# A change to a kernel

A Trainium2 kernel in Tile. Each change is traced through the code before it is run; then its result is given, and at the end why.

## The inputs

From the reference program:

~~~python
D_MODEL = 1024
BATCH = 1
SEQ = 1024
DEPTH = 1
ML_HEADS = 4
ML_HEAD_DIM = 256
ML_W = ML_HEADS * ML_HEAD_DIM
ML_CHUNK = 64
SC_W = D_MODEL
CONV_K = 3
SB_HEADS = 16
SB_HEAD_DIM = 64
SB_W = SB_HEADS * SB_HEAD_DIM
SB_BLOCK = 128
N_BRANCH = 3
D_FF = 4 * D_MODEL
EPS = 1e-6
SPLIT_SIZES = (ML_W, ML_W, ML_W, ML_W, ML_HEADS, ML_HEADS,
               SC_W, SC_W, SC_W,
               SB_W, SB_W, SB_W,
               D_MODEL, D_MODEL, D_MODEL)
N_IN = sum(SPLIT_SIZES)
kernel_name = "hybrid_mlstm_shortconv_stickbreaking_block"
_drawn_inputs = setup_inputs
def setup_inputs(seed: int = 0) -> dict:
    key = jax.random.key(seed)
    ks = jax.random.split(key, 16)
    nrm = jax.random.normal
    x = nrm(ks[0], (BATCH, SEQ, D_MODEL), jnp.float32)
    norm_mix_g = 1.0 + 0.02 * nrm(ks[1], (DEPTH, D_MODEL), jnp.float32)
    w_in = nrm(ks[2], (DEPTH, D_MODEL, N_IN), jnp.float32) * D_MODEL ** -0.5
    b_if = jnp.concatenate([
        0.1 * nrm(ks[3], (DEPTH, ML_HEADS), jnp.float32),
        jnp.linspace(3.0, 6.0, ML_HEADS, dtype=jnp.float32)[None, :]
        + 0.1 * nrm(ks[4], (DEPTH, ML_HEADS), jnp.float32)], axis=-1)
    ml_norm_g = 1.0 + 0.02 * nrm(ks[5], (DEPTH, ML_W), jnp.float32)
    conv_w = nrm(ks[6], (DEPTH, CONV_K, SC_W), jnp.float32) * CONV_K ** -0.5
    w_ml_proj = nrm(ks[7], (DEPTH, ML_W, D_MODEL), jnp.float32) * ML_W ** -0.5
    w_sc_proj = nrm(ks[8], (DEPTH, SC_W, D_MODEL), jnp.float32) * SC_W ** -0.5
    w_sb_proj = nrm(ks[9], (DEPTH, SB_W, D_MODEL), jnp.float32) * SB_W ** -0.5
    w_out = nrm(ks[10], (DEPTH, D_MODEL, D_MODEL), jnp.float32) * D_MODEL ** -0.5
    norm_mlp_g = 1.0 + 0.02 * nrm(ks[11], (DEPTH, D_MODEL), jnp.float32)
    w_up = nrm(ks[12], (DEPTH, D_MODEL, D_FF), jnp.float32) * D_MODEL ** -0.5
    w_down = nrm(ks[13], (DEPTH, D_FF, D_MODEL), jnp.float32) * D_FF ** -0.5
    norm_final_g = 1.0 + 0.02 * nrm(ks[14], (D_MODEL,), jnp.float32)
    return {"x": x, "norm_mix_g": norm_mix_g, "w_in": w_in, "b_if": b_if,
            "ml_norm_g": ml_norm_g, "conv_w": conv_w, "w_ml_proj": w_ml_proj,
            "w_sc_proj": w_sc_proj, "w_sb_proj": w_sb_proj, "w_out": w_out,
            "norm_mlp_g": norm_mlp_g, "w_up": w_up, "w_down": w_down,
            "norm_final_g": norm_final_g}
def setup_inputs(seed=0):
    import zlib
    import numpy as np
    out = dict(_drawn_inputs(seed))
    spreads = {}
    factors = {'ml_norm_g': 6.076, 'norm_mlp_g': 3.568, 'norm_final_g': 2.872}
    for name, (base, spread) in spreads.items():
        noise = np.random.default_rng([zlib.crc32(name.encode()), seed]).standard_normal(out[name].shape)
        drawn = base * np.exp(spread * noise) if base else spread * noise
        out[name] = __import__('jax').numpy.asarray(drawn.astype(out[name].dtype))
    for name, factor in factors.items():
        out[name] = (out[name] * factor).astype(out[name].dtype)
    return out
~~~

## The kernel

This version passes the check below. Parts that the changes do not touch are left out, as marked.

~~~python
from collections import deque
from contextlib import ExitStack
import concourse.bass as bass
import concourse.tile as tile
from concourse import mybir
from concourse.masks import make_identity
from concourse._compat import with_exitstack
F32 = mybir.dt.float32
F32R = mybir.dt.float32r
AF = mybir.ActivationFunctionType
ALU = mybir.AluOpType
PSUM = bass.MemoryType.PSUM
DRAM = bass.MemoryType.DRAM
P = 128
S = 1024
D = 1024
KO = D // P
FF = 4096
EPS = 1e-6
GW = 516
WW = 1056
WP = WW // 2
C_Q, C_K, C_V, C_O = 0, 1024, 2048, 3072
C_SCB, C_SCC, C_SCU = 4104, 5128, 6152
C_SBQ, C_SBK, C_SBV = 7176, 8200, 9224
C_GML, C_GSC, C_GSB = 10248, 11272, 12296
N_R, N_F = 64, 23
N_RAW, N_HI, N_LO, N_SM = 2, 5, 5, 160
GROUPS = ((0, 1), (2, 3), (4, 5, 6, 7))
AHEAD = 2000
NSC = 4
# ... lines 32 to 50 left out
):
    nc = tc.nc
    x, out = x[0], out[0]
    w_in, w_out, w_up, w_down = w_in[0], w_out[0], w_up[0], w_down[0]
    w_ml_proj, w_sc_proj, w_sb_proj = w_ml_proj[0], w_sc_proj[0], w_sb_proj[0]
    cp = ctx.enter_context(tc.tile_pool(name="cp", bufs=1))
    pp = ctx.enter_context(tc.tile_pool(name="pp", bufs=1, space=PSUM))
    dr = ctx.enter_context(tc.tile_pool(name="dr", bufs=1, space=DRAM))
    owner = {}
    class Ring:
        def __init__(self, tiles, tag):
            self.tag, self.tiles = tag, list(tiles)
            self.free = deque(tiles)
            for t in tiles:
                owner[id(t)] = self
        def get(self):
            assert self.free, self.tag
            return self.free.popleft()
        def carve(self, tag, n):
            return Ring([self.get() for _ in range(n)], tag)
        def absorb(self, *rings):
            for r in rings:
                for t in r.tiles:
                    owner[id(t)] = self
                self.free.extend(r.free)
    def free(*ts):
        for t in ts:
            owner[id(t)].free.append(t)
    def ring(pool, tag, n, shape, dt):
        return Ring([pool.tile(shape, dt, tag=f"{tag}{i}", name=f"{tag}{i}") for i in range(n)], tag)
    ring_r = ring(cp, "gr", N_R, [P, GW], F32R)
    ring_f = ring(cp, "gf", N_F, [P, GW], F32)
    ring_wr = ring(cp, "wr", N_RAW, [P, WW], F32)
# ... lines 84 to 87 left out
    def g(name):
        return rings[name].get()
    def plan(base, **counts):
        for n, c in counts.items():
            rings[n] = base.carve(n, c)
    def unplan(base, *names):
        base.absorb(*[rings.pop(n) for n in names])
    smalls = cp.tile([P, N_SM], F32, tag="smalls", name="smalls")
    small_at = [0]
    def small(n=1):
        o = small_at[0] if small_at[0] + n <= N_SM else 0
        small_at[0] = o + n
        return smalls[:, o:o + n]
    def f32(ap):
        return ap.bitcast(F32)
    mm = nc.tensor.matmul
    def mm3(ps, lh, ll, rh, rl, start, stop, chain=False):
        mm(ps, lh, rh, start=start, stop=False, skip_group_check=chain)
        mm(ps, lh, rl, start=False, stop=False, skip_group_check=chain)
        mm(ps, ll, rh, start=False, stop=stop, skip_group_check=chain)
    def split(hi, lo, src, scale=None):
        if scale is None:
            nc.scalar.activation(hi, src, AF.Copy)
            nc.vector.tensor_tensor(lo, src, f32(hi), ALU.subtract)
        else:
            nc.scalar.activation(hi, src, AF.Copy, scale=scale)
            nc.vector.scalar_tensor_tensor(lo, src, scale, f32(hi), ALU.mult, ALU.subtract)
    def load_split(src, k, parts):
        raw = ring_wr.get()
        n = k * src.shape[-1]
        dst = raw[:, :n]
        nc.sync.dma_start(dst if k == 1 else dst.rearrange("p (k c) -> p k c", k=k), src)
        w = n // len(parts)
        for i, (hi, lo) in enumerate(parts):
            split(hi[:, :w], lo[:, :w], raw[:, i * w:(i + 1) * w])
        free(raw)
    def load_w(w, k0, k, c0, n, kp):
        parts = [(ring_wh.get(), ring_wl.get()) for _ in range(k // kp)]
        load_split(w[k0 * P:(k0 + k) * P, c0:c0 + n].rearrange("(k p) c -> p k c", p=P), k, parts)
        return parts
# ... lines 128 to 142 left out
    def dense_ws(w, c0, rhs, evac):
        for _ in steps_ws(w, c0, rhs, evac):
            pass
    def steps_as(c0, n, evac, order=range(8), parts=None, need=None):
        for tt in order:
            yield need
# ... lines 149 to 161 left out
    def dense_as(*a, **k):
        for _ in steps_as(*a, **k):
            pass
    ident = cp.tile([P, P], F32, tag="ident", name="ident")
    make_identity(nc, ident)
    gmix = cp.tile([P, KO], F32, tag="gmix", name="gmix")
    gml = cp.tile([P, KO], F32, tag="gml", name="gml")
    cw = cp.tile([P, 3, KO], F32, tag="cw", name="cw")
    bif = cp.tile([P, 8], F32, tag="bif", name="bif")
    mhalf = cp.tile([P, 4], F32, tag="mhalf", name="mhalf")
    one_c = cp.tile([P, 1], F32, tag="one_c", name="one_c")
    nc.vector.memset(mhalf, -0.5)
    nc.vector.memset(one_c, 1.0)
    def rstd_of(dst, ssq, n, w=1):
        ms = small(4)
        nc.vector.tensor_scalar(ms[:, :w], ssq, 1.0 / n, EPS, ALU.mult, ALU.add)
        nc.gpsimd.tensor_tensor(dst, ms[:, :w], mhalf[:, :w], ALU.pow)
    plan(banks, tp=2)
    hT = [[None, None] for _ in range(KO)]
    xs = [None] * 8
    def load_x(tt):
        xs[tt] = [ring_f.get(), ring_f.get()]
        for c in range(2):
            eng = nc.scalar if c and tt == 0 else nc.sync
            eng.dma_start(xs[tt][c][:, :512], x[tt * P:(tt + 1) * P, c * 512:(c + 1) * 512])
# ... lines 187 to 200 left out
        for tt in grp:
# ... lines 202 to 229 left out
        for tt in grp:
            free(*xs[tt])
    yml_d = [dr.tile([P, S], F32, tag=f"yml{i}", name=f"yml{i}") for i in range(8)]
    ysc_d = [dr.tile([P, S], F32, tag=f"ysc{i}", name=f"ysc{i}") for i in range(8)]
    ysb_d = [dr.tile([P, S], F32, tag=f"ysb{i}", name=f"ysb{i}") for i in range(8)]
    mb_d = [dr.tile([4, 512], F32, tag=f"mb{i}", name=f"mb{i}") for i in range(2)]
    dec_d = dr.tile([4, 4], F32, tag="decd", name="decd")
    colq = cp.tile([P, 8, 4, 4], F32, tag="colq", name="colq")
    decb = cp.tile([P, 4, 4], F32, tag="decb", name="decb")
    gcol = cp.tile([P, 8, 8], F32, tag="gcol", name="gcol")
# ... lines 240 to 287 left out
        def ev_o(tt, ps):
            if tt % 2 == 0:
                st["e"][tt // 2] = g("e")
            e = st["e"][tt // 2][:, (tt % 2) * 256:(tt % 2 + 1) * 256]
            if h == 3:
                nc.vector.tensor_tensor(gcol[:, tt, :], ps[:, 256:264], bif, ALU.add)
            nc.vector.tensor_scalar(e, ps[:, 0:256], -1.0, 87.0, ALU.mult, ALU.min)
            nc.scalar.activation(e, e, AF.Exp)
# ... lines 296 to 298 left out
        def ev_q(j):
            def f(th, ps):
                hi, lo = g("q"), g("q")
                split(hi[:, :512], lo[:, :512], ps)
                st["q"][j][th] = (hi, lo)
            return f
        def ev_k(j):
            def f(th, ps):
                k = g("k32")
                hi, lo = g("k"), g("k")
                nc.scalar.activation(k[:, :512], ps, AF.Copy, scale=0.0625)
                split(hi[:, :512], lo[:, :512], k[:, :512])
                st["k"][j][th] = (hi, lo)
                st["k32"][j][th] = k
            return f
        def ev_v(tt, ps):
            v = g("v")
            split(v[:, 0:256], v[:, 258:514], ps[:, :256])
            nc.gpsimd.memset(f32(v[:, 256:257]), 1.0)
            nc.gpsimd.memset(f32(v[:, 257:258]), 0.0)
            nc.gpsimd.memset(f32(v[:, 514:516]), 0.0)
            st["v"][tt] = v
# ... lines 321 to 447 left out
        def ev(tt, ps):
            v = g("V")
            v4 = v[:, 0:512].rearrange("p (a b d) -> p a b d", a=2, b=4)
            p4 = ps[:, 0:256].rearrange("p (a b d) -> p a b d", a=2, b=2)
            split(v4[:, :, 0::3, :], v4[:, :, 1:3, :], p4)
            vt[tt] = v
        def whole(f):
            next(f)
            yield "V", 8
            yield from f
        return vt, whole(steps_as(C_SBV + j4 * 256, 256, ev, range(7, -1, -1)))
    def sb_qk(p):
        Q = [[None, None], [None, None]]
        T = [[None, None] for _ in range(4)]
        A, B, r = slice(0, 64), slice(64, 128), slice(0, 512)
        def cp(dst, src):
            nc.sync.dma_start(f32(dst), f32(src))
        def ev_q(th, ps):
            a, b, lo = g("Q"), g("Q"), g("Q")
            split(a[:, r], lo[:, r], ps)
            cp(b[B, r], lo[B, r])
            cp(b[A, r], a[B, r])
            cp(a[B, r], lo[A, r])
            free(lo)
            Q[0][th], Q[1][th] = a, b
        def ev_k(th, ps):
            t1, t2, t3, t4 = [g("T") for i in range(4)]
            split(t1[:, r], t3[:, r], ps)
            for s, d in ((t1, t2), (t3, t4)):
                cp(d[A, r], s[B, r])
                cp(d[B, r], s[B, r])
            for s in (t1, t3):
                cp(s[B, r], s[A, r])
            for i, t in enumerate((t1, t2, t3, t4)):
                T[i][th] = t
# ... lines 483 to 561 left out
    BANK = (0, 2, 0, 1, 0, 1, 0)
    FIRST = (True, True, False, True, False, False, False)
    ORDER = (0, 3, 2, 1, 4, 5, 6)
    def move(src, dst, n=None):
        ts = [src.free.popleft() for _ in range(len(src.free) if n is None else n)]
        for t in ts:
            owner[id(t)] = dst
        dst.tiles.extend(ts)
        dst.free.extend(ts)
        return ts
    def pool_tt(dst, a, b, op):
        nc.gpsimd.tensor_tensor(dst[:, :512], a[:, :512], b[:, :512], op)
    def left(get, a11, a12, a21, a22):
        s1, s2, s3, s4 = [get() for _ in range(4)]
        pool_tt(s1, a21, a22, ALU.add)
        pool_tt(s2, s1, a11, ALU.subtract)
        pool_tt(s3, a11, a21, ALU.subtract)
        pool_tt(s4, a12, s2, ALU.subtract)
        return (a11, a12, s2, s1, s3, s4, a22), (s1, s2, s3, s4)
    def right(get, b11, b12, b21, b22):
        t1, t2, t3, t4 = [get() for _ in range(4)]
        pool_tt(t1, b12, b11, ALU.subtract)
        pool_tt(t2, b22, t1, ALU.subtract)
        pool_tt(t3, b22, b12, ALU.subtract)
        pool_tt(t4, b21, t2, ALU.subtract)
        return (b11, b21, t2, t1, t3, b22, t4), (t1, t2, t3, t4)
    def blocks_load(w, c0, get):
        a = [[None, None], [None, None]]
        for k in range(2):
            for n in range(2):
                q = get()
                a[n][k] = q
                nc.sync.dma_start(q[:, :512].rearrange("p (k c) -> p k c", k=4),
                                  w[k * 512:(k + 1) * 512, c0 + n * P:c0 + (n + 1) * P]
                                  .rearrange("(k p) c -> p k c", p=P))
        return a
    def w_part(wts, src):
        wh, wl = wts.get(), wts.get()
        split(wh[:, :512], wl[:, :512], src[:, :512])
        return wh, wl
    t_d = [[dr.tile([P, 512], F32, tag=f"td{i}_{k}", name=f"td{i}_{k}") for k in range(4)] for i in range(4)]
    def sums_h(k, ring):
        b11, b12, b21, b22 = [ring.get() for _ in range(4)]
        for t, (hi, lo) in zip((b11, b12, b21, b22), (hT[k][0], hT[k][1], hT[4 + k][0], hT[4 + k][1])):
            pool_tt(t, f32(hi), f32(lo), ALU.add)
        for i, (d, p, q) in enumerate(((b11, b12, b11), (b12, b22, b12), (b22, b22, b11), (b21, b21, b22))):
            pool_tt(d, p, q, ALU.subtract)
            nc.sync.dma_start(t_d[i][k], d[:, :512])
        free(b11, b12, b21, b22)
    def sc_unit(ct):
        cs, zs = [None, None], [None, None]
        def ev_c(th, ps):
            cs[th] = g("sc")
            nc.scalar.activation(cs[th][:, :512], ps, AF.Copy)
        def ev_u(th, ps):
            z = g("sc")
            zs[th] = z
            if th == 0:
                nc.gpsimd.memset(z[:, 0:2], 0.0)
            else:
                nc.gpsimd.tensor_copy(z[:, 0:2], zs[0][:, 512:514])
            nc.vector.tensor_tensor(z[:, 2:514], cs[th][:, :512], ps, ALU.mult)
            t = cs[th]
            nc.vector.tensor_scalar(t[:, :512], z[:, 2:514], cw[:, 2, ct:ct + 1], None, ALU.mult)
            nc.vector.scalar_tensor_tensor(t[:, :512], z[:, 1:513], cw[:, 1, ct:ct + 1], t[:, :512], ALU.mult, ALU.add)
            nc.vector.scalar_tensor_tensor(t[:, :512], z[:, 0:512], cw[:, 0, ct:ct + 1], t[:, :512], ALU.mult, ALU.add)
            if th == 1:
                free(*zs)
        def ev_b(th, ps):
            t = cs[th]
            nc.vector.tensor_tensor(t[:, :512], t[:, :512], ps, ALU.mult)
            nc.sync.dma_start(ysc_d[ct][:, th * 512:(th + 1) * 512], t[:, :512])
            free(t)
        return [(C_SCC + ct * P, ev_c), (C_SCU + ct * P, ev_u), (C_SCB + ct * P, ev_b)]
    def free_all(a):
        for r in a:
            for hl in r:
                free(*hl)
    merged = [[None, None] for _ in range(KO)]
    mhl = [[None, None] for _ in range(KO)]
    sg_d = [[[dr.tile([P, 512], F32, tag=f"sg{b}_{i}_{t}", name=f"sg{b}_{i}_{t}") for t in range(2)] for i in range(KO)]
            for b in range(3)]
    plan(banks, acc=2, z=2, av=2)
    plan(ring_r, q=8, k=8, v=8, ph=4, ks=2, C=2)
    plan(ring_f, e=4, k32=4, nmb=2, C32=1, ft=8, sc=4)
    for h in (3, 0, 1, 2):
        st = ml_proj(h)
        with tc.high_priority(offset=AHEAD):
            ml_attn(h, st)
        sums_h(h, rings["sc"])
    unplan(ring_r, "q", "k", "v", "ph", "ks", "C")
    unplan(ring_f, "e", "k32", "nmb", "C32", "ft")
    plan(ring_r, Q=6, T=10, V=8, ah=8)
    plan(ring_f, u=6, be=10, yo=2, avt=1)
    conv = [u for ct in range(NSC) for u in sc_unit(ct)]
    fill = []
    def step():
        for f in fill:
            if (f[1] is None or len(rings[f[1][0]].free) >= f[1][1]) and len(ring_wh.free) >= f[2]:
                f[1] = next(f[0], False)
                f[2] = f[3]
                if f[1] is False:
                    fill.remove(f)
                return True
        return False
    def add(*gens, parts=2, later=0):
        for f in gens:
            fill.append([f, next(f), parts, later])
    def chain(units):
        for c0, ev in units:
            yield from steps_ws(w_in, c0, hT, ev)
    def gate_block(ct):
        def ev_g(th, ps):
            t = g("sc")
            nc.scalar.activation(t[:, :512], ps, AF.Sigmoid)
            nc.sync.dma_start(sg_d[0][ct][th], t[:, :512])
            free(t)
        return [(C_GML + ct * P, ev_g)]
    def apply(p, G, hh, ga, vt):
        while [f for f in fill if f[0] is vgen[id(vt)]]:
            assert step()
        yo = yos.pop() if hh else g("yo")
        yo = sb_av(p, G, hh, ga, vt, yo)
        if hh == 0:
            yos.append(yo)
        elif p % 2 == 1:
            free(vt[2 * G + 1], vt[2 * G])
    yos = []
    vt, gv = sb_v(0)
    vgen = {id(vt): gv}
    Q, T, gq, gk = sb_qk(0)
    add(gk, gq)
    add(gv, parts=4)
    late = None
    for p in range(8):
        while step():
            pass
        assert not [f for f in fill if f[0] is not gv]
        add(later=2, *[chain(conv[len(conv) * p // 8:len(conv) * (p + 1) // 8] + (gate_block(0) + gate_block(1) if p == 7 else []))])
# ... lines 701 to 731 left out
    for i, d in ((3, 0), (2, 2), (4, 1), (6, 3)):
        hB[i] = []
        for k in range(4):
# ... lines 735 to 738 left out
            hB[i].append((hi, lo))
    quarters = Ring([t[:, o:o + 512] for t in ring_wr.tiles for o in (0, 528)], "q")
    own_q = move(ring_f, quarters, 4)
    wts = Ring(ring_wh.tiles + ring_wl.tiles, "wts")
    for k in range(4):
        free(*hT[k][1])
    own_w = move(ring_r, wts)
    def unit(c0, off=0, last=None):
        a = blocks_load(w_in, c0, quarters.get)
        parts, made = left(ring_f.get, a[0][0], a[0][1], a[1][0], a[1][1])
        bank = [None] * 3
        s = {}
        o = slice(off, off + 512)
        for i in ORDER:
            wh, wl = w_part(wts, parts[i])
            if FIRST[i]:
                bank[BANK[i]] = g("p")
            ps = bank[BANK[i]]
            for k in range(4):
                ks = slice(k * P, (k + 1) * P)
                rh, rl = hB[i][k]
                mm3(ps, wh[:, ks], wl[:, ks], rh[:, :512], rl[:, :512], FIRST[i] and k == 0, k == 3, True)
            free(wh, wl)
            if i in (0, 2, 3):
                s[i] = ring_f.get()
                nc.scalar.activation(s[i][:, o], ps, AF.Copy)
            elif i == 6:
                s[6] = ring_f.get()
                nc.scalar.activation(s[6][:, o], ps, last or AF.Copy)
                free(ps)
            else:
                j = {1: 0, 4: 3, 5: 2}[i]
                nc.vector.tensor_tensor(s[j][:, o], s[j][:, o], ps, ALU.add)
                if i != 4:
                    free(ps)
        free(*made, *[q for r in a for q in r])
        return [[s[0], s[2]], [s[6], s[3]]]
    def conv_units(ct):
        cs = unit(C_SCC + ct * P, 2)
        us = unit(C_SCU + ct * P)
        for n in range(2):
            for th in range(2):
                z, t = cs[n][th], us[n][th][:, :512]
                if th == 0:
                    nc.gpsimd.memset(z[:, 0:2], 0.0)
                else:
                    nc.gpsimd.tensor_copy(z[:, 0:2], cs[n][0][:, 512:514])
                nc.vector.tensor_tensor(z[:, 2:514], z[:, 2:514], t, ALU.mult)
                nc.vector.tensor_scalar(t, z[:, 2:514], cw[:, 2, ct + n:ct + n + 1], None, ALU.mult)
                nc.vector.scalar_tensor_tensor(t, z[:, 1:513], cw[:, 1, ct + n:ct + n + 1], t, ALU.mult, ALU.add)
                nc.vector.scalar_tensor_tensor(t, z[:, 0:512], cw[:, 0, ct + n:ct + n + 1], t, ALU.mult, ALU.add)
            free(*cs[n])
        bs = unit(C_SCB + ct * P)
        for n in range(2):
            for th in range(2):
                t = bs[n][th][:, :512]
                nc.gpsimd.tensor_tensor(t, t, us[n][th][:, :512], ALU.mult)
                nc.sync.dma_start(ysc_d[ct + n][:, th * 512:(th + 1) * 512], t)
            free(*us[n], *bs[n])
    for ct in range(NSC, KO, 2):
        conv_units(ct)
    for b, c0 in enumerate((C_GML, C_GSC, C_GSB)):
        for ct in range(2 if b == 0 else 0, KO, 2):
            sg = unit(c0 + ct * P, 0, AF.Sigmoid)
            for n, th in ((0, 0), (1, 1), (0, 1), (1, 0)):
                v = sg[n][th][:, :512]
                if (n, th) != (1, 0):
                    nc.scalar.activation(v, v, AF.Sigmoid)
                nc.sync.dma_start(sg_d[b][ct + n][th], v)
            free(*sg[0], *sg[1])
    for i in ORDER:
        for hl in hB[i]:
            free(*hl)
    for t in own_w:
        wts.free.remove(t)
        owner[id(t)] = ring_r
        ring_r.free.append(t)
    for t in own_q:
        quarters.free.remove(t)
        owner[id(t)] = ring_f
        ring_f.free.append(t)
    ring_wh = Ring(ring_wh.tiles, "wh")
    ring_wl = Ring(ring_wl.tiles, "wl")
    unplan(banks, "p")
    plan(banks, acc=6, tp=2)
    def branch(b, w, yd):
        y = []
        for ko in range(KO):
            y.append([(ring_r.get(), ring_r.get()) for _ in range(2)])
            for th in range(2):
                hi, lo = y[ko][th]
                nc.sync.dma_start(f32(lo[:, :512]), yd[ko][:, th * 512:(th + 1) * 512])
                nc.scalar.activation(hi[:, :512], f32(lo[:, :512]), AF.Copy)
                nc.vector.tensor_tensor(lo[:, :512], f32(lo[:, :512]), f32(hi[:, :512]), ALU.subtract)
        for ct in range(KO):
            sg = [ring_f.get() for _ in range(2)]
            for th in range(2):
                nc.sync.dma_start(sg[th][:, :512], sg_d[b][ct][th])
            def ev_p(th, ps):
                s = sg[th][:, :512]
                nc.vector.tensor_tensor(s, s, ps, ALU.mult)
                if b == 0:
                    merged[ct][th] = sg[th]
                    return
                m = merged[ct][th][:, :512]
                nc.vector.tensor_tensor(m, m, s, ALU.add)
                free(sg[th])
            dense_ws(w, ct * P, y, ev_p)
        free_all(y)
    branch(0, w_ml_proj, yml_d)
    branch(1, w_sc_proj, ysc_d)
    branch(2, w_sb_proj, ysb_d)
    def load_rows(w, r0):
        res = [(g("wd"), g("wd")) for _ in range(2)]
        load_split(w[r0:r0 + P, :], 1, res)
        return res
    x1_d = [[dr.tile([P, 512], F32, tag=f"x1{i}_{c}", name=f"x1{i}_{c}") for c in range(2)] for i in range(8)]
    WHOLE = (0, 1, 6)
    gd = [[[dr.tile([P, 2, 2, 256], F32, tag=f"gd{j}_{i}_{h}", name=f"gd{j}_{i}_{h}") for h in range(1 if i in WHOLE else 2)]
           for i in range(7)] for j in range(FF // 512)]
    gmlp = cp.tile([P, KO], F32, tag="gmlp", name="gmlp")
    ssq = gcol[:, :, 0:2]
    rs2 = gcol[:, :, 4]
    nc.sync.dma_start(gmlp, norm_mlp_g[0].rearrange("(k p) -> p k", p=P))
    plan(ring_r, mh=32, wd=32)
    wo = []
    for ko in range(KO):
        for th in range(2):
            hi, lo = g("mh"), g("mh")
            m = merged[ko][th]
            split(hi[:, :512], lo[:, :512], m[:, :512])
            free(m)
            mhl[ko][th] = (hi, lo)
        if ko > 0:
            wo.append(load_rows(w_out, (ko - 1) * P))
    wo.append(load_rows(w_out, D - P))
    quarters = Ring([t[:, o:o + 512] for t in ring_wr.tiles for o in (0, 528)], "q")
    wts = Ring(ring_wh.tiles + ring_wl.tiles, "wts")
    def operand(ring, srcs):
        hl = [(ring.get(), ring.get()) for _ in srcs]
        for (hi, lo), src in zip(hl, srcs):
            split(hi[:, :512], lo[:, :512], src[:, :512])
        return hl
    h2 = [[None] * KO for _ in range(2)]
    hB = [None] * 7
    t1 = [None] * 4
    def sums23(o, eng):
        for k in range(4):
            eng.tensor_tensor(t1[k][:, o], h2[1][4 + k][:, o], t1[k][:, o], ALU.subtract)
        for k in range(4):
            eng.tensor_tensor(h2[1][k][:, o], h2[1][4 + k][:, o], h2[1][k][:, o], ALU.subtract)
    for c in range(2):
        for tt in range(8):
            th, tl = divmod(tt, 4)
            sl = slice(tl * P, (tl + 1) * P)
            if tl == 0:
                for k in range(4):
                    h2[th][c * 4 + k] = ring_f.get()
            xt = ring_f.get()
            nc.sync.dma_start(xt[:, :512], x[tt * P:(tt + 1) * P, c * 512:(c + 1) * 512])
            ps = g("acc")
            for ko in range(KO):
                lh, ll = mhl[ko][th]
                rh, rl = wo[ko][c]
                mm3(ps, lh[:, sl], ll[:, sl], rh[:, :512], rl[:, :512], ko == 0, ko == KO - 1)
            nc.vector.tensor_tensor(xt[:, :512], xt[:, :512], ps, ALU.add)
            nc.scalar.dma_start(x1_d[tt][c], xt[:, :512])
            pt = g("tp")
            for k in range(4):
                nc.tensor.transpose(pt[:, k * P:(k + 1) * P], xt[:, k * P:(k + 1) * P], ident)
            for k in range(4):
                nc.scalar.activation(h2[th][c * 4 + k][:, sl], pt[:, k * P:(k + 1) * P], AF.Copy,
                                     scale=gmlp[:, c * 4 + k:c * 4 + k + 1])
            free(pt)
            nc.scalar.activation(ps, xt[:, :512], AF.Square, accum_out=ssq[:, tt, c:c + 1])
            free(ps, xt)
            if c == 1 and tt == 3:
                for ko in range(KO):
                    free(*mhl[ko][0])
                hB[1] = operand(rings["mh"], h2[0][4:])
            if c == 1 and tt in (5, 6):
                sums23(slice(0, 256) if tt == 5 else slice(256, 384), nc.gpsimd)
            if c == 1 and tl == 0 and th == 0:
                ua = blocks_load(w_up, 0, quarters.get)
                ul = left(ring_f.get, ua[0][0], ua[0][1], ua[1][0], ua[1][1])
                first = [w_part(wts, ul[0][i]) for i in range(5)]
                free(*ua[0], ua[1][0], *ul[1][:3])
        if c == 0:
# ... lines 927 to 929 left out
            for k in range(4):
                t1[k] = ring_f.get()
                pool_tt(t1[k], h2[1][k], h2[0][k], ALU.subtract)
                free(h2[0][k])
            hB[3] = operand(rings["wd"], t1)
    for ko in range(KO):
        free(*wo[ko][1], *mhl[ko][1])
    unplan(ring_r, "mh", "wd")
    def up_operand(i):
        if i == 2:
            sums23(slice(384, 512), nc.vector)
            hB[2] = operand(ring_r, t1)
        elif i == 4:
            hB[4] = operand(ring_r, h2[1][:4])
            free(*h2[1][:4])
        elif i == 5:
            hB[5] = operand(ring_r, h2[1][4:])
            free(*h2[1][4:])
        elif i == 6:
            t4 = h2[0][4:]
            for k in range(4):
                pool_tt(t4[k], t4[k], t1[k], ALU.subtract)
            free(*t1)
            hB[6] = operand(ring_r, t4)
            free(*t4)
    unplan(banks, "acc", "tp")
    plan(banks, p=8)
    def up_tail(u, s):
        parts, made = left(ring_f.get, s[0], s[6], s[2], s[3])
        for i in (0, 1, 6, 3, 2, 4, 5):
            d = [t[:, :, u % 2, :] for t in gd[u // 2][i]]
            v = parts[i][:, :512]
            if i in WHOLE:
                nc.sync.dma_start(d[0], v.rearrange("p (a c) -> p a c", a=2))
                continue
            hi, lo = gts.get(), gts.get()
            split(hi[:, :512], lo[:, :512], v)
            for dd, t in zip(d, (hi, lo)):
                nc.sync.dma_start(dd, f32(t[:, :512]).rearrange("p (a c) -> p a c", a=2))
            free(hi, lo)
        free(*made, *s.values())
    NU = FF // 256
    for u in range(NU):
        if u == 0:
            a, (parts, made) = ua, ul
        else:
            a = blocks_load(w_up, 2 * u * P, quarters.get)
            parts, made = left(ring_f.get, a[0][0], a[0][1], a[1][0], a[1][1])
        bank = [None] * 3
        s = {}
        for i in (0, 3, 1, 2, 4, 5, 6) if u == 0 else ORDER:
            wh, wl = first[i] if u == 0 and i < 5 else w_part(wts, parts[i])
            if hB[i] is None:
                up_operand(i)
            if FIRST[i]:
                bank[BANK[i]] = g("p")
            ps = bank[BANK[i]]
            for k in range(4):
                ks = slice(k * P, (k + 1) * P)
                rh, rl = hB[i][k]
                mm3(ps, wh[:, ks], wl[:, ks], rh[:, :512], rl[:, :512], FIRST[i] and k == 0, k == 3, True)
            free(wh, wl)
            if i in (0, 2, 3):
                s[i] = ring_f.get()
                nc.scalar.activation(s[i][:, :512], ps, AF.Copy)
            elif i == 6:
                s[6] = ring_f.get()
                nc.scalar.activation(s[6][:, :512], ps, AF.Relu)
                free(ps)
            else:
                j = {1: 0, 4: 3, 5: 2}[i]
                nc.vector.tensor_tensor(s[j][:, :512], s[j][:, :512], ps, ALU.add)
                if i != 4:
                    free(ps)
            if i in (1, 4, 5, 6):
                v = s[{1: 0, 4: 3, 5: 2, 6: 6}[i]][:, :512]
                if i != 6:
                    nc.scalar.activation(v, v, AF.Relu)
                nc.scalar.activation(v, v, AF.Square)
        if u == 0:
            free(made[3], a[1][1])
            own_q = move(ring_f, quarters, 6)
            gts = Ring([], "gts")
            move(ring_r, gts, 6)
            move(ring_r, wts)
        else:
            free(*made, *[q for r in a for q in r])
        if u == NU // 2:
            for tt in range(8):
                ss = small()
                nc.vector.tensor_tensor(ss, ssq[:, tt, 0:1], ssq[:, tt, 1:2], ALU.add)
                rs = small()
                rstd_of(rs, ss, D)
                nc.vector.tensor_tensor(rs2[:, tt:tt + 1], rs, rs, ALU.mult)
        if u < NU - 1:
            up_tail(u, s)
    for t in own_q:
        quarters.tiles.remove(t)
        quarters.free.remove(t)
        owner[id(t)] = ring_f
        ring_f.free.append(t)
    for i in ORDER:
        for hl in hB[i]:
            free(*hl)
    move(ring_r, wts)
    x1 = {}
    def finish(tt):
        sq = small(2)
        for c in range(2):
            scr = ring_f.get()
            nc.scalar.activation(scr[:, :512], x1[tt, c][:, :512], AF.Square, accum_out=sq[:, c:c + 1])
            free(scr)
        ss = small()
        nc.vector.tensor_tensor(ss, sq[:, 0:1], sq[:, 1:2], ALU.add)
        rs = small()
        rstd_of(rs, ss, D)
        for c in range(2):
            v = x1[tt, c][:, :512]
            if c == 0 or tt in (6, 7):
                nc.vector.scalar_tensor_tensor(v, v, rs, gf[c][:, :512], ALU.mult, ALU.mult)
            else:
                nc.scalar.activation(v, v, AF.Copy, scale=rs)
                nc.gpsimd.tensor_tensor(v, v, gf[c][:, :512], ALU.mult)
            (nc.scalar if tt == 7 and c else nc.sync).dma_start(out[tt * P:(tt + 1) * P, c * 512:(c + 1) * 512], v)
    NJ = FF // 512
    def down_raw(j, k):
        if j == 0 and k == 1:
            b = [[ring_f.get(), ring_f.get()] for _ in range(2)]
            for r in range(2):
                f0 = (j * 4 + k * 2 + r) * P
                for c in range(2):
                    nc.sync.dma_start(b[r][c][:, :512], w_down[f0:f0 + P, c * 512:(c + 1) * 512])
            return b, [t for r in b for t in r]
        raw = [ring_wr.get(), ring_wr.get()]
        for r in range(2):
            f0 = (j * 4 + k * 2 + r) * P
            nc.sync.dma_start(raw[r][:, :1024], w_down[f0:f0 + P, :])
        return [[raw[r][:, c * 512:(c + 1) * 512] for c in range(2)] for r in range(2)], raw
    def down_left(j, tp, i):
        hi, lo = wts.get(), wts.get()
        src = [t[:, tp].rearrange("p k c -> p (k c)") for t in gd[j][i]]
        if i in WHOLE:
            nc.sync.dma_start(f32(lo[:, :512]), src[0])
            nc.scalar.activation(hi[:, :512], f32(lo[:, :512]), AF.Copy)
            nc.vector.tensor_tensor(lo[:, :512], f32(lo[:, :512]), f32(hi[:, :512]), ALU.subtract)
        else:
            nc.sync.dma_start(f32(hi[:, :512]), src[0])
            nc.sync.dma_start(f32(lo[:, :512]), src[1])
        return hi, lo
    for j in range(NJ):
        wB = [[None, None] for _ in range(7)]
        gl = [None] * 7
        if j == 0:
            blocks, held = [], []
            for k in range(2):
                b, raw = down_raw(j, k)
                parts, made = right(ring_f.get, b[0][0], b[0][1], b[1][0], b[1][1])
                blocks.append(parts)
                held += [*raw, *made]
            for i in ORDER:
                gl[i] = down_left(j, 0, i)
                for k in range(2):
                    wB[i][k] = w_part(wts, blocks[k][i])
            free(*held)
        else:
            for k in range(2):
                b, raw = down_raw(j, k)
                parts, made = right(ring_f.get, b[0][0], b[0][1], b[1][0], b[1][1])
                for i in range(7):
                    wB[i][k] = w_part(wts, parts[i])
                free(*raw, *made)
        if j == NJ - 1:
            gf = [ring_f.get() for _ in range(2)]
            for c in range(2):
                nc.sync.dma_start(gf[c][:, :512], norm_final_g.unsqueeze(0)[:, c * 512:(c + 1) * 512].broadcast_to([P, 512]))
        for tp in range(2):
            if j or tp:
                for i in ORDER:
                    gl[i] = down_left(j, tp, i)
            bank = [[None] * 3 for _ in range(2)]
            for i in ORDER:
                for t in range(2):
                    if FIRST[i]:
                        bank[t][BANK[i]] = g("p")
                    ps = bank[t][BANK[i]]
                    for k in range(2):
                        o = slice(k * 256 + t * P, k * 256 + (t + 1) * P)
                        rh, rl = wB[i][k]
                        mm3(ps, gl[i][0][:, o], gl[i][1][:, o], rh[:, :512], rl[:, :512], FIRST[i] and k == 0, k == 1, True)
                    tl = tp * 2 + t
                    tt, c = ((tl, 0), (tl, 0), (tl, 1), (4 + tl, 1), (4 + tl, 1), (tl, 1), (4 + tl, 0))[i]
                    r2 = rs2[:, tt:tt + 1]
                    if (tt, c) not in x1:
                        x1[tt, c] = ring_f.get()
                        nc.scalar.activation(x1[tt, c][:, :512], ps, AF.Copy, scale=r2)
                    elif i in (0, 3):
                        sn = ring_f.get()
                        acc = x1[tt, c][:, :512]
                        nc.scalar.activation(sn[:, :512], ps, AF.Copy, scale=r2)
                        nc.gpsimd.tensor_tensor(acc, acc, sn[:, :512], ALU.add)
                        free(sn)
                    else:
                        acc = x1[tt, c][:, :512]
                        nc.vector.scalar_tensor_tensor(acc, ps, r2, acc, ALU.mult, ALU.add)
                    if i in (1, 5, 6):
                        free(ps)
                    if 1 <= j <= 4 and i == 2 * (j - 1) % 7:
                        xr = ring_f.get()
                        v = (tl + 4 * (j // 3), j % 2)
                        nc.sync.dma_start(xr[:, :512], x1_d[v[0]][v[1]])
                        acc = x1[v][:, :512]
                        nc.gpsimd.tensor_tensor(acc, acc, xr[:, :512], ALU.add)
                        free(xr)
                    if j == NJ - 1 and i in (5, 6):
                        finish(tl if i == 5 else 4 + tl)
                free(*gl[i])
            if j == 0 and tp == 0:
                up_tail(NU - 1, s)
                move(gts, wts)
        for i in ORDER:
            free(*wB[i][0], *wB[i][1])
_INS = ["x", "norm_mix_g", "w_in", "b_if", "ml_norm_g", "conv_w", "w_ml_proj", "w_sc_proj",
        "w_sb_proj", "w_out", "norm_mlp_g", "w_up", "w_down", "norm_final_g"]
_OUTS = [((1, 1024, 1024), "float32")]
def kernel(**inputs):
    import numpy as _np
    import concourse.bacc as _bacc
    import concourse.tile as _tile
    from concourse import mybir as _mybir
    from concourse.bass_utils import run_bass_kernel_spmd as _run
    nc = _bacc.Bacc("TRN2", target_bir_lowering=False, num_devices=1)
    arrays, args = {}, []
    for name in _INS:
        a = _np.ascontiguousarray(inputs[name])
        arrays[f"in_{name}_dram"] = a
        args.append(nc.dram_tensor(f"in_{name}_dram", a.shape, _mybir.dt.from_np(a.dtype), kind="ExternalInput").ap())
    for i, (shape, dtype) in enumerate(_OUTS):
        dt = _mybir.dt.from_np(_np.dtype(dtype))
        args.append(nc.dram_tensor(f"out_{i}_dram", shape, dt, kind="ExternalOutput").ap())
    with _tile.TileContext(nc, schedule_with_timeline_sim=True) as tc:
        hybrid_block_kernel(tc, *args)
    r = _run(nc, [arrays], core_ids=[0])
    got = tuple(r.results[0][f"out_{i}_dram"] for i in range(len(_OUTS)))
    return got[0]
~~~

## The check

Each version is built for the chip and then run in the instruction-level simulator with its race detector on. The run must end, and the outputs must be finite and agree with the reference within bounds. A version can fail by a data race, a semaphore race, a deadlock, NaN or inf, wrong values, a read of memory that it has not written, or a refusal by the build. The simulator fills memory that was never written with NaN and refuses most reads of bytes that still belong to an earlier tile. Tile gives a tile its slot at its first write; tiles of one tag take their slots in the order in which the code first writes them, while other ready work may be reordered; a deadlock over slots is found when the kernel is built.

## Change 1, to the kernel above

~~~diff
--- before.py
+++ after.py
@@ -633,6 +633,19 @@
             nc.sync.dma_start(ysc_d[ct][:, th * 512:(th + 1) * 512], t[:, :512])
             free(t)
         return [(C_SCC + ct * P, ev_c), (C_SCU + ct * P, ev_u), (C_SCB + ct * P, ev_b)]
+    NJ = FF // 512
+    wt_d = [[[dr.tile([P, 512], F32, tag=f"wt{i}_{j}_{k}", name=f"wt{i}_{j}_{k}") for k in range(2)] for j in range(NJ)]
+            for i in range(4)]
+    def sums_down(j, k):
+        b11, b12, b21, b22 = [ring_f.get() for _ in range(4)]
+        for r, row in enumerate(((b11, b12), (b21, b22))):
+            f0 = (j * 4 + k * 2 + r) * P
+            for c in range(2):
+                nc.sync.dma_start(row[c][:, :512], w_down[f0:f0 + P, c * 512:(c + 1) * 512])
+        for i, (d, p, q) in enumerate(((b11, b12, b11), (b12, b22, b12), (b22, b22, b11), (b21, b21, b22))):
+            pool_tt(d, p, q, ALU.subtract)
+            nc.sync.dma_start(wt_d[i][j][k], d[:, :512])
+        free(b11, b12, b21, b22)
     def free_all(a):
         for r in a:
             for hl in r:
@@ -797,6 +810,7 @@
             free(*us[n], *bs[n])
     for ct in range(NSC, KO, 2):
         conv_units(ct)
+    todo = [(j, k) for j in range(NJ) for k in range(2)]
     for b, c0 in enumerate((C_GML, C_GSC, C_GSB)):
         for ct in range(2 if b == 0 else 0, KO, 2):
             sg = unit(c0 + ct * P, 0, AF.Sigmoid)
@@ -806,6 +820,9 @@
                     nc.scalar.activation(v, v, AF.Sigmoid)
                 nc.sync.dma_start(sg_d[b][ct + n][th], v)
             free(*sg[0], *sg[1])
+            for _ in range(2 if len(todo) > 6 else 1):
+                if todo:
+                    sums_down(*todo.pop(0))
     for i in ORDER:
         for hl in hB[i]:
             free(*hl)
@@ -853,9 +870,7 @@
         load_split(w[r0:r0 + P, :], 1, res)
         return res
     x1_d = [[dr.tile([P, 512], F32, tag=f"x1{i}_{c}", name=f"x1{i}_{c}") for c in range(2)] for i in range(8)]
-    WHOLE = (0, 1, 6)
-    gd = [[[dr.tile([P, 2, 2, 256], F32, tag=f"gd{j}_{i}_{h}", name=f"gd{j}_{i}_{h}") for h in range(1 if i in WHOLE else 2)]
-           for i in range(7)] for j in range(FF // 512)]
+    gd = [[dr.tile([P, 2, 2, 256], F32, tag=f"gd{j}_{i}", name=f"gd{j}_{i}") for i in range(7)] for j in range(NJ)]
     gmlp = cp.tile([P, KO], F32, tag="gmlp", name="gmlp")
     ssq = gcol[:, :, 0:2]
     rs2 = gcol[:, :, 4]
@@ -957,16 +972,7 @@
     def up_tail(u, s):
         parts, made = left(ring_f.get, s[0], s[6], s[2], s[3])
         for i in (0, 1, 6, 3, 2, 4, 5):
-            d = [t[:, :, u % 2, :] for t in gd[u // 2][i]]
-            v = parts[i][:, :512]
-            if i in WHOLE:
-                nc.sync.dma_start(d[0], v.rearrange("p (a c) -> p a c", a=2))
-                continue
-            hi, lo = gts.get(), gts.get()
-            split(hi[:, :512], lo[:, :512], v)
-            for dd, t in zip(d, (hi, lo)):
-                nc.sync.dma_start(dd, f32(t[:, :512]).rearrange("p (a c) -> p a c", a=2))
-            free(hi, lo)
+            nc.sync.dma_start(gd[u // 2][i][:, :, u % 2, :], parts[i][:, :512].rearrange("p (a c) -> p a c", a=2))
         free(*made, *s.values())
     NU = FF // 256
     for u in range(NU):
@@ -1009,8 +1015,6 @@
         if u == 0:
             free(made[3], a[1][1])
             own_q = move(ring_f, quarters, 6)
-            gts = Ring([], "gts")
-            move(ring_r, gts, 6)
             move(ring_r, wts)
         else:
             free(*made, *[q for r in a for q in r])
@@ -1021,10 +1025,8 @@
                 rs = small()
                 rstd_of(rs, ss, D)
                 nc.vector.tensor_tensor(rs2[:, tt:tt + 1], rs, rs, ALU.mult)
-        if u < NU - 1:
-            up_tail(u, s)
-    for t in own_q:
-        quarters.tiles.remove(t)
+        up_tail(u, s)
+    for t in own_q[:4]:
         quarters.free.remove(t)
         owner[id(t)] = ring_f
         ring_f.free.append(t)
@@ -1051,103 +1053,77 @@
                 nc.scalar.activation(v, v, AF.Copy, scale=rs)
                 nc.gpsimd.tensor_tensor(v, v, gf[c][:, :512], ALU.mult)
             (nc.scalar if tt == 7 and c else nc.sync).dma_start(out[tt * P:(tt + 1) * P, c * 512:(c + 1) * 512], v)
-    NJ = FF // 512
-    def down_raw(j, k):
-        if j == 0 and k == 1:
-            b = [[ring_f.get(), ring_f.get()] for _ in range(2)]
-            for r in range(2):
-                f0 = (j * 4 + k * 2 + r) * P
-                for c in range(2):
-                    nc.sync.dma_start(b[r][c][:, :512], w_down[f0:f0 + P, c * 512:(c + 1) * 512])
-            return b, [t for r in b for t in r]
-        raw = [ring_wr.get(), ring_wr.get()]
-        for r in range(2):
-            f0 = (j * 4 + k * 2 + r) * P
-            nc.sync.dma_start(raw[r][:, :1024], w_down[f0:f0 + P, :])
-        return [[raw[r][:, c * 512:(c + 1) * 512] for c in range(2)] for r in range(2)], raw
+    def down_right(j, k, i):
+        q = quarters.get()
+        if i in (0, 1, 5):
+            f0 = (j * 4 + k * 2 + (i > 0)) * P
+            c = 512 if i == 5 else 0
+            nc.sync.dma_start(q[:, :512], w_down[f0:f0 + P, c:c + 512])
+        else:
+            nc.sync.dma_start(q[:, :512], wt_d[{3: 0, 4: 1, 2: 2, 6: 3}[i]][j][k])
+        hl = w_part(wts, q)
+        free(q)
+        return hl
     def down_left(j, tp, i):
         hi, lo = wts.get(), wts.get()
-        src = [t[:, tp].rearrange("p k c -> p (k c)") for t in gd[j][i]]
-        if i in WHOLE:
-            nc.sync.dma_start(f32(lo[:, :512]), src[0])
-            nc.scalar.activation(hi[:, :512], f32(lo[:, :512]), AF.Copy)
-            nc.vector.tensor_tensor(lo[:, :512], f32(lo[:, :512]), f32(hi[:, :512]), ALU.subtract)
-        else:
-            nc.sync.dma_start(f32(hi[:, :512]), src[0])
-            nc.sync.dma_start(f32(lo[:, :512]), src[1])
+        nc.sync.dma_start(f32(lo[:, :512]), gd[j][i][:, tp].rearrange("p k c -> p (k c)"))
+        nc.scalar.activation(hi[:, :512], f32(lo[:, :512]), AF.Copy)
+        nc.vector.tensor_tensor(lo[:, :512], f32(lo[:, :512]), f32(hi[:, :512]), ALU.subtract)
         return hi, lo
-    for j in range(NJ):
-        wB = [[None, None] for _ in range(7)]
-        gl = [None] * 7
-        if j == 0:
-            blocks, held = [], []
-            for k in range(2):
-                b, raw = down_raw(j, k)
-                parts, made = right(ring_f.get, b[0][0], b[0][1], b[1][0], b[1][1])
-                blocks.append(parts)
-                held += [*raw, *made]
-            for i in ORDER:
-                gl[i] = down_left(j, 0, i)
-                for k in range(2):
-                    wB[i][k] = w_part(wts, blocks[k][i])
-            free(*held)
-        else:
-            for k in range(2):
-                b, raw = down_raw(j, k)
-                parts, made = right(ring_f.get, b[0][0], b[0][1], b[1][0], b[1][1])
-                for i in range(7):
-                    wB[i][k] = w_part(wts, parts[i])
-                free(*raw, *made)
-        if j == NJ - 1:
-            gf = [ring_f.get() for _ in range(2)]
-            for c in range(2):
-                nc.sync.dma_start(gf[c][:, :512], norm_final_g.unsqueeze(0)[:, c * 512:(c + 1) * 512].broadcast_to([P, 512]))
-        for tp in range(2):
-            if j or tp:
-                for i in ORDER:
-                    gl[i] = down_left(j, tp, i)
-            bank = [[None] * 3 for _ in range(2)]
-            for i in ORDER:
-                for t in range(2):
-                    if FIRST[i]:
-                        bank[t][BANK[i]] = g("p")
-                    ps = bank[t][BANK[i]]
-                    for k in range(2):
-                        o = slice(k * 256 + t * P, k * 256 + (t + 1) * P)
-                        rh, rl = wB[i][k]
-                        mm3(ps, gl[i][0][:, o], gl[i][1][:, o], rh[:, :512], rl[:, :512], FIRST[i] and k == 0, k == 1, True)
-                    tl = tp * 2 + t
-                    tt, c = ((tl, 0), (tl, 0), (tl, 1), (4 + tl, 1), (4 + tl, 1), (tl, 1), (4 + tl, 0))[i]
-                    r2 = rs2[:, tt:tt + 1]
+    def down_step(ps, i, j, t, gl, wB):
+        tp, tt = divmod(t, 2)
+        for k in range(2):
+            o = slice(k * 256 + tt * P, k * 256 + (tt + 1) * P)
+            mm3(ps, gl[tp][0][:, o], gl[tp][1][:, o], wB[k][0][:, :512], wB[k][1][:, :512],
+                i in (0, 1, 3) and j == 0 and k == 0, j == NJ - 1 and k == 1, True)
+    def down_take(ps, i, t):
+        tt, c = ((t, 0), (t, 0), (t, 1), (4 + t, 1), (4 + t, 1), (t, 1), (4 + t, 0))[i]
+        acc = x1[tt, c][:, :512]
+        nc.vector.scalar_tensor_tensor(acc, ps, rs2[:, tt:tt + 1], acc, ALU.mult, ALU.add)
+        if i in (1, 5, 6):
+            free(ps)
+        if i in (5, 6):
+            ready.append(tt)
+    gf = [ring_f.get() for _ in range(2)]
+    for c in range(2):
+        nc.sync.dma_start(gf[c][:, :512], norm_final_g.unsqueeze(0)[:, c * 512:(c + 1) * 512].broadcast_to([P, 512]))
+    ready = []
+    bank0 = bank1 = None
+    for i in (0, 1, 2, 3, 5, 4, 6):
+        if i in (0, 1, 3):
+            new = [g("p") for _ in range(4)]
+            if i == 0:
+                bank0 = new
+            else:
+                bank1 = new
+        bank = bank1 if i in (1, 3, 5) else bank0
+        ops = []
+        for j in range(NJ):
+            wB = [down_right(j, k, i) for k in range(2)]
+            gl = [down_left(j, tp, i) for tp in range(2)]
+            if j == 2:
+                for t in range(4):
+                    tt, c = ((t, 0), (t, 0), (t, 1), (4 + t, 1), (4 + t, 1), (t, 1), (4 + t, 0))[i]
                     if (tt, c) not in x1:
                         x1[tt, c] = ring_f.get()
-                        nc.scalar.activation(x1[tt, c][:, :512], ps, AF.Copy, scale=r2)
-                    elif i in (0, 3):
-                        sn = ring_f.get()
-                        acc = x1[tt, c][:, :512]
-                        nc.scalar.activation(sn[:, :512], ps, AF.Copy, scale=r2)
-                        nc.gpsimd.tensor_tensor(acc, acc, sn[:, :512], ALU.add)
-                        free(sn)
-                    else:
-                        acc = x1[tt, c][:, :512]
-                        nc.vector.scalar_tensor_tensor(acc, ps, r2, acc, ALU.mult, ALU.add)
-                    if i in (1, 5, 6):
-                        free(ps)
-                    if 1 <= j <= 4 and i == 2 * (j - 1) % 7:
-                        xr = ring_f.get()
-                        v = (tl + 4 * (j // 3), j % 2)
-                        nc.sync.dma_start(xr[:, :512], x1_d[v[0]][v[1]])
-                        acc = x1[v][:, :512]
-                        nc.gpsimd.tensor_tensor(acc, acc, xr[:, :512], ALU.add)
-                        free(xr)
-                    if j == NJ - 1 and i in (5, 6):
-                        finish(tl if i == 5 else 4 + tl)
-                free(*gl[i])
-            if j == 0 and tp == 0:
-                up_tail(NU - 1, s)
-                move(gts, wts)
-        for i in ORDER:
-            free(*wB[i][0], *wB[i][1])
+                        nc.sync.dma_start(x1[tt, c][:, :512], x1_d[tt][c])
+            if i < 6:
+                for t in range(4):
+                    down_step(bank[t], i, j, t, gl, wB)
+                free(*[a for hl in wB + gl for a in hl])
+            else:
+                ops.append((wB, gl))
+        for t in range(4):
+            if i == 6:
+                for j in range(NJ):
+                    wB, gl = ops[j]
+                    down_step(bank[t], i, j, t, gl, wB)
+            down_take(bank[t], i, t)
+            if i == 6:
+                finish(ready.pop())
+        if i == 5:
+            while ready:
+                finish(ready.pop(0))
 _INS = ["x", "norm_mix_g", "w_in", "b_if", "ml_norm_g", "conv_w", "w_ml_proj", "w_sc_proj",
         "w_sb_proj", "w_out", "norm_mlp_g", "w_up", "w_down", "norm_final_g"]
 _OUTS = [((1, 1024, 1024), "float32")]
~~~

### Trace

1. Hunks, in the order of the diff.
 - `wt_d` (4 x 8 x 2 DRAM tiles of [128, 512] F32, each with its own tag) and `sums_down`, which uses four `ring_f` tiles, Pool subtractions and sync DMAs. `NJ` moves up here.
 - `todo` and the calls to `sums_down` after each gate unit.
 - `gd` becomes one F32 DRAM tile per (j, i); `WHOLE` goes.
 - `up_tail` stores `parts[i]` unsplit, and `gts` goes.
 - `up_tail` runs for every u, and only `own_q[:4]` returns to `ring_f`.
 - The down phase is rewritten with i outermost, accumulating all j in PSUM banks `bank0` and `bank1`. `x1` starts from `x1_d`.

2. Does `sums_down` form the right sums? The old `right` gives t1 = b12-b11, t2 = b22-t1, t3 = b22-b12, t4 = b21-t2. The new tuples run in order: `(b11, b12, b11)` leaves t1 in b11; `(b12, b22, b12)` leaves t3 in b12, with b22 still raw; `(b22, b22, b11)` leaves t2 in b22; `(b21, b21, b22)` leaves t4 in b21. So `wt_d[0..3]` hold t1, t3, t2, t4. The map `{3: 0, 4: 1, 2: 2, 6: 3}` reads t1, t3, t2, t4 for i = 3, 4, 2, 6, and the old tuple `(b11, b21, t2, t1, t3, b22, t4)` agrees. For i = 0, 1, 5 the row offset `(i > 0)` and column `512 if i == 5` name b11, b21, b22. Correct.

3. Is every `wt_d` tile written before it is read? `todo` has 16 pairs. The gate loop runs 3 + 4 + 4 = 11 times. Lengths go 16, 14, 12, 10, 8, 6 over five trips at two each, then one each for six trips: 0. Every pair is written, by exact count, and the reads come later in the code through the same DRAM tiles, which Tile orders.

4. The Pool operations are SBUF F32 with all 128 partitions on both sides. The Trainium skill's GPSIMD page warns that consecutive Pool instructions are no barrier between the cores; here each core reads only its own partitions, and Tile adds the waits anyway. The DMA out of `d` against the next load into the reused tile is a tracked write after read.

5. Space in `ring_f` for `sums_down`: `unit` itself peaks at four made plus four `s`, and `free(*sg[0], *sg[1])` precedes the call. Four fit, since `conv_units` has already held twelve.

6. `gd` layout. The write is `gd[u // 2][i][:, :, u % 2, :]` from `(a c)`, so a is the half of 256 tokens and dim 2 is the k block. The read `[:, tp]` flattened as `(k c)` gives k*256 + c. `down_step` takes `k * 256 + tt * P` with `tp, tt = divmod(t, 2)`: for t = 3, tp = 1 and offset 128 or 384, tokens 384 to 511 of the half. That is the old `tl = tp * 2 + t`. All 16 u values are now written inside the loop, u = 15 included, so gd[7] is complete.

7. Rings. At the end of u = 0, `hB` holds 7*4*2 = 56 of the 64 `ring_r` tiles; the other 8 go to `wts`, formerly 6 to `gts` and the remainder to `wts`. `wts` is 10 + 8 = 18, then 74 after `hB` is freed and moved. In the down phase each (i, j) takes 2*2 + 2*2 = 8 and frees them for i < 6. For i = 6 `ops` keeps 8*8 = 64, which fits in 74. Even on the 62 `ring_r` tiles that the old moves prove, there are 72.

8. `quarters` has 4 halves of `ring_wr` plus 6 borrowed tiles. Four go back, leaving six, and `down_right` uses one at a time and frees it. Is any returned tile still out? The last trip runs `free(*made, *[q for r in a for q in r])`, so all are in `quarters.free`. Leaving `quarters.tiles` untouched matters to no later line.

9. `ring_f` then has 23 - 2 = 21. Its down use is 2 for `gf`, 16 for `x1`, and 1 for `scr` in `finish`: 19. Some lines that return the `sc`, `u` and `be` carves are left out, but the old j = 7 trip held 16 `x1` plus 4 `made`, so at least 20 tiles came back; a shortage would need two missing, and the counts printed show none.

10. PSUM banks. `p` has 8 and every up unit frees its three. i = 0 takes 4 and i = 1 takes 4, all eight. `down_take` frees the four of i = 1. i = 3 takes them again as `bank1`, i = 5 adds and frees them, and i = 6 frees `bank0`. No `get` meets an empty ring.

11. Does a start flag clear a live sum? `start` holds only for i in (0, 1, 3), j = 0, k = 0, and each t has its own whole bank. The Trainium skill's PSUM page states that `first_mm` clears the bits of the whole bank and that later matmuls without it accumulate where bits are set. So `bank0` runs 0, 2, 4, 6 and `bank1` runs 3, 5. The order (0, 1, 2, 3, 5, 4, 6) keeps both chains. The read by `down_take` between i = 0 and i = 2 is ordered by Tile against the next matmul on that tile.

12. Do the sums reach the right targets? i = 0 and 1 go to (t, 0); i = 2 and 5 to (t, 1); i = 3 and 4 to (4+t, 1); i = 6 to (4+t, 0). The tuple is unchanged. `bank0` at each take holds the running sum over all j, and `rs2` is a per-row factor, so one multiply after the sum equals the eight old ones.

13. Is `x1` written before `down_take`? At j = 2 the DMA from `x1_d[tt][c]` fills 512 columns: new entries at i = 0, 2, 3 and 6, four each. The residual is counted once, replacing the old `xr` adds. The `scalar_tensor_tensor` has one PSUM tensor input, `ps`, and SBUF otherwise, which is legal for VectorE.

14. `finish`: after i = 5, `ready` is 0 to 3, with columns 0 from i = 0, 1 and columns 1 from 2, 5. i = 4 appends nothing. At i = 6 each t appends 4+t and pops it; (4+t, 1) was finished by i = 4. `gf` is loaded before. All eight rows go out once.

15. Leftover names: `gts`, `WHOLE`, `down_raw` have no remaining use; `right` is merely unused. `down_left` writes `f32(lo)` by DMA, copies to `hi`, then rounds `lo` in the subtraction, so both operands are produced before the matmul.

16. Weighing: no step left a fault. The riskiest new access is the held set of 64 `wts` tiles at i = 6, closed by `move(ring_r, wts)` after the `hB` frees, along with the `wt_d` reads, closed by the exact 16 pairs of the `todo` loop. The forecast is that the version passes; the residual doubt lies in `ring_f` carves returned on lines left out.

Verdict before the run: it passes the check (chance of passing: 90 in 100).

### Result

The version passed the check. It also gave the right result on a Trainium2 chip.

## Why change 1 passed

A near version produced NaN or inf:

~~~text
NonfiniteError: wt2_7_1_475 has 65536 nan elements, 100%
~~~

From that version to this one:

~~~diff
--- before.py
+++ after.py
@@ -821,5 +821,5 @@
                 nc.sync.dma_start(sg_d[b][ct + n][th], v)
             free(*sg[0], *sg[1])
-            for _ in range(2 if len(todo) > 8 else 1):
+            for _ in range(2 if len(todo) > 6 else 1):
                 if todo:
                     sums_down(*todo.pop(0))
~~~

The easiest place to break was the fill of `wt_d`, whose producer count depends on another loop's trip count. The gate loop runs 3 + 4 + 4 = 11 times, and `todo` holds 8 x 2 = 16 pairs. With `2 if len(todo) > 6 else 1`, five trips take two pairs each and bring 16 down to 6; six more trips take one each and reach 0. All four tiles of every pair are therefore written before `down_right` reads them.

The near version's `> 8` gives two pairs on only four trips, 16 down to 8. The remaining seven trips take one each and leave one pair. Pairs pop from the front, so the one left is (7, 1), and `wt_d[0..3][7][1]` are never written.

The message names `wt2_7_1`, with 65536 NaN elements: 128 x 512, the whole tile. It is `wt2` because the down loop goes 0, 1, 2, and i = 2 is the first to read `wt_d`, through `{3: 0, 4: 1, 2: 2, 6: 3}`. The deciding rule comes from the check: memory never written holds NaN. The loop counts come from the code.

The trace in hindsight. The forecast was right. Step 3 decided it, by counting 16 pairs against 11 trips and listing the lengths down to 0; that is exactly where the near version fails. Step 9 is false in "a shortage would need two missing": of 23 tiles, 2 stay in `quarters` and 19 are used, so two missing would still leave 19, and three must be missing. Step 9 also leaned on left-out carves; the old j = 7 trip proves 20 tiles where 21 are needed. The pass settles that doubt, since `ring_f` did not run out.

To carry over. When a precompute is spread over the trips of another loop by a threshold, run the countdown by hand to the last trip and check that the list reaches zero before the first read of its results.
